# Layer-1 input projection: the first two weight pairs multiplied in plain float32 before the split hi/lo scheme takes over

A Trainium2 kernel in raw Bass, reviewed for correctness before it was run.

## The reference

~~~python
import jax, jax.numpy as jnp
from jax import lax
import numpy as np
D_MODEL = 1024
BATCH = 1
SEQ = 2048
DEPTH = 2
DEC_BATCH = 8
DEC_SEQ = 16
PAST_LEN = 128
CHUNK = 64
N_PAST_CHUNKS = 8
PAST_BAND = N_PAST_CHUNKS * CHUNK
BAND = (N_PAST_CHUNKS + 1) * CHUNK
MIX_WIDTH = 3 * D_MODEL // 4
X_WIDTH = D_MODEL // 4
D_INNER = MIX_WIDTH + X_WIDTH
HD_A = 64
H_A = MIX_WIDTH // HD_A
REL_CLIP = 128
DK_B = 128
DV_B = 128
H_B = MIX_WIDTH // DK_B
H_X = 4
HD_X = X_WIDTH // H_X
N_MEM = 256
N_MIXERS = 2
N_A = (DEPTH + 1) // 2
N_B = DEPTH // 2
D_PROJ = 3 * MIX_WIDTH + X_WIDTH + D_INNER
EPS = 1e-6
NEG = -1e30
F32 = jnp.float32
kernel_name = 'hybrid_streaming_encoder_step'
def rmsnorm(x, g):
    x32 = x.astype(F32)
    y = x32 * lax.rsqrt(jnp.mean(x32 * x32, axis=-1, keepdims=True) + EPS)
    return (y * g.astype(F32)).astype(x.dtype)
def heads(t, h, d):
    return t.reshape(*t.shape[:-1], h, d)
def rel_bias_lookup(table, dist):
    idx = jnp.clip(dist, -REL_CLIP, REL_CLIP) + REL_CLIP
    return table[:, idx].astype(F32)
def band_attn_prompt(q, k, v, table):
    b, t = q.shape[:2]
    nc = t // CHUNK
    qc = q.reshape(b, nc, CHUNK, H_A, HD_A)
    pad = ((0, 0), (N_PAST_CHUNKS, 0), (0, 0), (0, 0), (0, 0))
    kp = jnp.pad(k.reshape(b, nc, CHUNK, H_A, HD_A), pad)
    vp = jnp.pad(v.reshape(b, nc, CHUNK, H_A, HD_A), pad)
    kb = jnp.concatenate([kp[:, j:j + nc] for j in range(N_PAST_CHUNKS + 1)], axis=2)
    vb = jnp.concatenate([vp[:, j:j + nc] for j in range(N_PAST_CHUNKS + 1)], axis=2)
    s = jnp.einsum('bcqhd,bckhd->bchqk', qc, kb).astype(F32) * (HD_A ** -0.5)
    dist = PAST_BAND + jnp.arange(CHUNK)[:, None] - jnp.arange(BAND)[None, :]
    s = s + rel_bias_lookup(table, dist)
    valid = (jnp.arange(BAND) // CHUNK)[None, :] >= (N_PAST_CHUNKS - jnp.arange(nc))[:, None]
    s = jnp.where(valid[None, :, None, None, :], s, NEG)
    p = jax.nn.softmax(s, axis=-1).astype(v.dtype)
    o = jnp.einsum('bchqk,bckhd->bcqhd', p, vb)
    return o.reshape(b, t, MIX_WIDTH)
def band_attn_sample(q, k, v, k_cache, v_cache, table):
    b, s_len = q.shape[:2]
    L = k_cache.shape[1]
    kk = jnp.concatenate([k_cache.astype(k.dtype), k], axis=1)
    vv = jnp.concatenate([v_cache.astype(v.dtype), v], axis=1)
    s = jnp.einsum('bqhd,bkhd->bhqk', q, kk).astype(F32) * (HD_A ** -0.5)
    dist = L + jnp.arange(s_len)[:, None] - jnp.arange(L + s_len)[None, :]
    s = s + rel_bias_lookup(table, dist)
    p = jax.nn.softmax(s, axis=-1).astype(v.dtype)
    o = jnp.einsum('bhqk,bkhd->bqhd', p, vv)
    return o.reshape(b, s_len, MIX_WIDTH)
def hgrn2_inputs(a, b, c, lb):
    q = heads(a, H_B, DK_B).astype(F32)
    z = heads(b, H_B, DK_B).astype(F32)
    i = heads(c, H_B, DV_B).astype(F32)
    lbh = lb.reshape(H_B, DK_B)
    log_f = jnp.logaddexp(jnp.log(lbh), jnp.log1p(-lbh) + jax.nn.log_sigmoid(z))
    k = (1.0 - lbh) * jax.nn.sigmoid(-z)
    return q, k, i, log_f
def hgrn2_block(S, q, k, i, log_f):
    t = q.shape[1]
    A = jnp.cumsum(log_f, axis=1)
    causal = jnp.tril(jnp.ones((t, t), dtype=bool))
    diff = A[:, :, None] - A[:, None, :]
    decay = jnp.exp(jnp.where(causal[None, :, :, None, None], diff, -jnp.inf))
    attn = jnp.einsum('bthk,btshk,bshk->bhts', q, decay, k)
    o = jnp.einsum('bhts,bshv->bthv', attn, i) + jnp.einsum('bthk,bhkv->bthv', q * jnp.exp(A), S)
    a_last = A[:, -1]
    S_new = jnp.exp(a_last)[..., None] * S + jnp.einsum('bshk,bshv->bhkv', k * jnp.exp(a_last[:, None] - A), i)
    return S_new, o
def hgrn2_prompt(q, k, i, log_f):
    b, t = q.shape[:2]
    nb = t // CHUNK
    def to_blocks(u):
        return u.reshape(b, nb, CHUNK, *u.shape[2:]).swapaxes(0, 1)
    S0 = jnp.zeros((b, H_B, DK_B, DV_B), F32)
    S, o = lax.scan(lambda S, xs: hgrn2_block(S, *xs), S0,
                    (to_blocks(q), to_blocks(k), to_blocks(i), to_blocks(log_f)))
    return S, o.swapaxes(0, 1).reshape(b, t, H_B, DV_B)
def hgrn2_out(o, g, dtype):
    o = rmsnorm(o, g.reshape(H_B, DV_B))
    return o.reshape(*o.shape[:-2], MIX_WIDTH).astype(dtype)
def mem_kv(mem, g, w):
    kv = rmsnorm(mem, g) @ w
    return heads(kv[..., :X_WIDTH], H_X, HD_X), heads(kv[..., X_WIDTH:], H_X, HD_X)
def cross_attn(q, mk, mv):
    s = jnp.einsum('bthd,bmhd->bhtm', q, mk.astype(q.dtype)).astype(F32) * (HD_X ** -0.5)
    p = jax.nn.softmax(s, axis=-1).astype(q.dtype)
    o = jnp.einsum('bhtm,bmhd->bthd', p, mv.astype(q.dtype))
    return o.reshape(*o.shape[:-2], X_WIDTH)
def in_proj(x, g, w):
    p = rmsnorm(x, g) @ w
    m = MIX_WIDTH
    return (p[..., :m], p[..., m:2 * m], p[..., 2 * m:3 * m],
            heads(p[..., 3 * m:3 * m + X_WIDTH], H_X, HD_X), p[..., 3 * m + X_WIDTH:])
def out_proj(x, mix_o, xq, mk, mv, gate, w):
    y = jnp.concatenate([mix_o, cross_attn(xq, mk, mv)], axis=-1) * jax.nn.silu(gate)
    return x + y @ w
def setup_inputs(seed: int = 0) -> dict:
    key = jax.random.key(seed)
    ks = jax.random.split(key, 18)
    band_len = min(PAST_BAND, PAST_LEN)
    def nrm(k, shape, s=1.0):
        return s * jax.random.normal(k, shape, F32)
    return {
        'x_prompt': nrm(ks[0], (BATCH, SEQ, D_MODEL)),
        'x_sample': nrm(ks[1], (DEC_BATCH, DEC_SEQ, D_MODEL)),
        'cache_a_k': nrm(ks[2], (N_A, DEC_BATCH, band_len, H_A, HD_A)),
        'cache_a_v': nrm(ks[3], (N_A, DEC_BATCH, band_len, H_A, HD_A)),
        'state_b': nrm(ks[4], (N_B, DEC_BATCH, H_B, DK_B, DV_B), 0.3),
        'cache_mem_k': nrm(ks[5], (DEPTH, DEC_BATCH, N_MEM, H_X, HD_X)),
        'cache_mem_v': nrm(ks[6], (DEPTH, DEC_BATCH, N_MEM, H_X, HD_X)),
        'mem_prompt': nrm(ks[7], (BATCH, N_MEM, D_MODEL)),
        'ln_g': 1.0 + nrm(ks[8], (DEPTH, D_MODEL), 0.02),
        'w_in': nrm(ks[9], (DEPTH, D_MODEL, D_PROJ), D_MODEL ** -0.5),
        'w_out': nrm(ks[10], (DEPTH, D_INNER, D_MODEL), D_INNER ** -0.5),
        'rel_bias_table': nrm(ks[11], (N_A, H_A, 2 * REL_CLIP + 1), 0.5),
        'lower_bounds': nrm(ks[12], (N_B, MIX_WIDTH)),
        'hgrn_norm_g': 1.0 + nrm(ks[13], (N_B, MIX_WIDTH), 0.02),
        'mem_norm_g': 1.0 + nrm(ks[14], (DEPTH, D_MODEL), 0.02),
        'w_mem_kv': nrm(ks[15], (DEPTH, D_MODEL, 2 * X_WIDTH), D_MODEL ** -0.5),
        'final_g': 1.0 + nrm(ks[16], (D_MODEL,), 0.02),
    }
def reference(x_prompt, x_sample, cache_a_k, cache_a_v, state_b, cache_mem_k, cache_mem_v, mem_prompt,
              ln_g, w_in, w_out, rel_bias_table, lower_bounds, hgrn_norm_g, mem_norm_g, w_mem_kv, final_g):
    lb_all = jnp.cumsum(jax.nn.softmax(lower_bounds.astype(F32), axis=0), axis=0)
    lb_all = lb_all - lb_all[:1]
    xp, xs = x_prompt, x_sample
    ak_p, av_p, sb_p, mk_pl, mv_pl, ak_s, av_s, sb_s = [], [], [], [], [], [], [], []
    for l in range(DEPTH):
        j = l // N_MIXERS
        mk_p, mv_p = mem_kv(mem_prompt, mem_norm_g[l], w_mem_kv[l])
        a_p, b_p, c_p, xq_p, g_p = in_proj(xp, ln_g[l], w_in[l])
        a_s, b_s, c_s, xq_s, g_s = in_proj(xs, ln_g[l], w_in[l])
        if l % N_MIXERS == 0:
            k_p, v_p = heads(b_p, H_A, HD_A), heads(c_p, H_A, HD_A)
            o_p = band_attn_prompt(heads(a_p, H_A, HD_A), k_p, v_p, rel_bias_table[j])
            k_s, v_s = heads(b_s, H_A, HD_A), heads(c_s, H_A, HD_A)
            o_s = band_attn_sample(heads(a_s, H_A, HD_A), k_s, v_s, cache_a_k[j], cache_a_v[j], rel_bias_table[j])
            keep = min(PAST_BAND, k_p.shape[1])
            ak_p.append(k_p[:, -keep:])
            av_p.append(v_p[:, -keep:])
            ak_s.append(k_s)
            av_s.append(v_s)
        else:
            S_p, o = hgrn2_prompt(*hgrn2_inputs(a_p, b_p, c_p, lb_all[j]))
            o_p = hgrn2_out(o, hgrn_norm_g[j], xp.dtype)
            S_s, o = hgrn2_block(state_b[j].astype(F32), *hgrn2_inputs(a_s, b_s, c_s, lb_all[j]))
            o_s = hgrn2_out(o, hgrn_norm_g[j], xs.dtype)
            sb_p.append(S_p.astype(xp.dtype))
            sb_s.append(S_s.astype(state_b.dtype))
        xp = out_proj(xp, o_p, xq_p, mk_p, mv_p, g_p, w_out[l])
        xs = out_proj(xs, o_s, xq_s, cache_mem_k[l], cache_mem_v[l], g_s, w_out[l])
        mk_pl.append(mk_p)
        mv_pl.append(mv_p)
    y_prompt = rmsnorm(xp, final_g)
    y_sample = rmsnorm(xs, final_g)
    return (y_prompt, y_sample, jnp.stack(ak_p), jnp.stack(av_p), jnp.stack(sb_p), jnp.stack(mk_pl), jnp.stack(mv_pl),
            jnp.stack(ak_s), jnp.stack(av_s), jnp.stack(sb_s))
_drawn_inputs = setup_inputs
def setup_inputs(seed=0):
    import zlib
    import numpy as np
    out = dict(_drawn_inputs(seed))
    spreads = {}
    factors = {'hgrn_norm_g': 6.024, 'mem_norm_g': 2.773, 'final_g': 2.858}
    for name, (base, spread) in spreads.items():
        noise = np.random.default_rng([zlib.crc32(name.encode()), seed]).standard_normal(out[name].shape)
        drawn = base * np.exp(spread * noise) if base else spread * noise
        out[name] = __import__('jax').numpy.asarray(drawn.astype(out[name].dtype))
    for name, factor in factors.items():
        out[name] = (out[name] * factor).astype(out[name].dtype)
    return out
~~~

## The kernel before

This version passed the check below.

Parts that the change does not touch are left out, as marked.

~~~python
from contextlib import ExitStack
import concourse.bass as bass
from concourse import mybir
F32 = mybir.dt.float32
F32R = mybir.dt.float32r
U32 = mybir.dt.uint32
ALU = mybir.AluOpType
ACT = mybir.ActivationFunctionType
AX_X = mybir.AxisListType.X
P = 128
D = 1024
KD = D // P
SEQ = 2048
NT = SEQ // P
TS = NT
NTOK = SEQ + P
SB, SL = 8, 16
MIX = 768
MG = MIX // P
HA, HD = 12, 64
HX = 4
NMEM = 256
XW = HX * HD
NG = (3 * MIX + XW + D) // P
CHUNK = 64
BAND = 640
CLIP = 128
EPS = 1e-6
DEPTH = 2
BIG = 1e30
GQ, GK, GV, GX, GG = 0, MG, 2 * MG, 3 * MG, 3 * MG + 2
HALF, SHALF = 2 * P, P // 2
PASSES, TERMS, WPAIRS = NT // 4, 7, NG // 2
STEPS = TERMS * WPAIRS
ORDER = [0, 1, 2] + list(range(GG // 2, NG // 2)) + list(range(3, GG // 2))
# ... lines 36 to 42 left out
BLOCKS = [(0, 512), (512, 512), (1024, 384), (1408, 384), (1792, 384)]
NBLK = len(BLOCKS)
def wait(eng, sem, value):
    if not (isinstance(value, int) and value <= 0):
        eng.wait_ge(sem, value)
def counted(eng, value):
    return value if isinstance(value, int) else eng.to_reg(value)
def sweep(eng, first, last, per, body):
    n = (last - first) // per
    for r in range(min(per, last - first)):
        body(first + r, r)
    if n > 1:
        with eng.Fori(1, n) as i:
            for r in range(per):
                body(i * per + (first + r), r)
    for r in range(n * per if n else last - first, last - first):
        body(first + r, r % per)
class Semaphores:
# ... lines 61 to 64 left out
    def __call__(self, name):
        self.held.append(self.ctx.enter_context(self.nc.semaphore(name)))
        return self.held[-1]
    def software(self, name):
        return self._software.enter_context(self.nc.semaphore(name))
# ... lines 70 to 82 left out
class Ahead:
    def __init__(self, sem, name):
        self.sem, self.loads = sem(name), []
    def issue(self, sp):
        for out, src in self.loads:
            sp.dma_start(out, src).then_inc(self.sem, 16)
    def wait(self, eng):
        eng.wait_ge(self.sem, 16 * len(self.loads))
class Keep:
    def __init__(self, sem, sb):
# ... lines 93 to 95 left out
    def borrow(self, nc):
        with ExitStack() as shadow:
            self.wkv = [shadow.enter_context(nc.sbuf_tensor(f"bg_wkvb{i}", [P, 2, 2 * XW], F32)) for i in range(2)]
            self.sq = shadow.enter_context(nc.sbuf_tensor("bg_sq", [P, D], mybir.dt.bfloat16))
    def borrow_more(self, sb_in):
        with ExitStack() as shadow:
            self.wkv += [sb_in(shadow)(f"bg_wkvb{i}", [P, 2, 2 * XW]) for i in (2, 3)]
    def widen(self, eng, ext, ext_row, h):
        eng.wait_ge(self.s_row, 16)
        eng.dma_start(ext[h:h + 1], ext_row[h:h + 1].unsqueeze(1).to_broadcast([1, P, 768])).then_inc(self.s_ext, 16)
class Early:
    COUNT, TILES = 5, [TS, 0, 1, 2, 3]
# ... lines 108 to 129 left out
    def scale(self, nc, dve, t):
        dve.wait_ge(self.s_rs, t + 1)
        nc.vector.tensor_scalar(self.x[t], self.x[t], self.rs[:, t:t + 1], None, ALU.mult).then_inc(self.s_xn, 1)
    def left(self, eng, s_stx):
        eng.wait_ge(self.s_ko, 16 * 5)
        eng.wait_ge(self.s_last, 16)
        for i in range(2):
            eng.wait_ge(s_stx[i], 16 * (NT // 2))
class Opening:
    RING = 5
    SWIDE = 2 * P + P
# ... lines 141 to 189 left out
class Sample:
    STEPS = 4
# ... lines 192 to 239 left out
class Halves:
    SLOTS = TERMS + 2
    SUMS = {0: ((0, 0), (1, 1), ALU.add), 2: ((1, 0), (0, 0), ALU.subtract), 4: ((0, 1), (1, 1), ALU.subtract),
            5: ((0, 0), (0, 1), ALU.add), 6: ((1, 0), (1, 1), ALU.add)}
    PLAIN = {1: (0, 0), 3: (1, 1)}
    def __init__(self, nc, sem, l):
        self.nc, self.l = nc, l
        self.sum, self.hi, self.lo = {}, {}, {}
        self.s_raw, self.s_hi, self.s_lo, self.s_add = (sem(f"x{l}_{n}") for n in ("raw", "hi", "lo", "add"))
    def slot(self, i, sb, shadowed):
        n, l = HALF + (SHALF if i < TERMS else 0), self.l
# ... lines 251 to 264 left out
    def of(self, store, p, j):
        return store[(TERMS * p + j) % self.SLOTS][:, :, 0:self.width(p)]
    def source(self, p, j):
        if p == 0:
            return self.raw0[self.PLAIN[j]][:] if j in self.PLAIN else self.of(self.sum, p, j)
        return self.of(self.sum, p, j) if j == 0 else {1: self.raw[0, 0], 2: self.raw[1, 0], 3: self.raw[1, 1],
                                                       4: self.raw[0, 1], 5: self.raw[0, 0], 6: self.spare}[j]
    MADE = {0: {0: 1, 2: 2, 4: 3, 5: 4, 6: 5}, 1: {0: 1, 6: 2, 2: 3, 5: 4, 4: 5}}
    def add(self, nc, dve, p, j):
        a, b, op = self.SUMS[j]
        raw = self.raw if p else self.raw0
        if p:
            dve.wait_ge(self.s_add, 5 * p + self.MADE[1][j] - 1)
            if j == 5:
                dve.wait_ge(self.s_lo, TERMS * p + 2)
        nc.vector.tensor_tensor(self.source(p, j), raw[a][:], raw[b][:], op).then_inc(self.s_add, 1)
    def high(self, nc, act, p, j):
        if j in self.SUMS:
            act.wait_ge(self.s_add, 5 * p + self.MADE[min(p, 1)][j])
        nc.scalar.copy(self.of(self.hi, p, j), self.source(p, j)).then_inc(self.s_hi, 1)
    def low(self, nc, dve, p, j):
        dve.wait_ge(self.s_hi, TERMS * p + j + 1)
        nc.vector.tensor_tensor(self.of(self.lo, p, j), self.source(p, j), self.of(self.hi, p, j).bitcast(F32),
                                ALU.subtract).then_inc(self.s_lo, 1)
class Terms:
    SUMS = {0: ((0, 0), (1, 1), ALU.add), 1: ((1, 0), (1, 1), ALU.add), 3: ((0, 0), (0, 1), ALU.add),
            5: ((1, 0), (0, 0), ALU.subtract), 6: ((0, 1), (1, 1), ALU.subtract)}
    PLAIN = {2: (1, 1), 4: (0, 0)}
    ON_DVE, ON_POOL = (0, 1, 3), (5, 6)
    def __init__(self, sem, l, w_in, tsum):
        self.l, self.tsum = l, tsum
        self.pairs = w_in[l].rearrange("(k p) (c n) -> c p k n", p=P, n=2 * P)
        self.raw, self.first = [], []
        self.hi, self.lo, self.sum = {}, {}, {}
        self.s_w = [sem.software(f"pj{l}_w{i}") for i in range(2)]
        self.s_dve, self.s_pool, self.s_hi, self.s_lo, self.s_mm = (sem(f"pj{l}_{n}") for n in ("wdve", "wpool", "wh", "wl", "mm"))
        self.s_tst = {j: sem(f"pj{l}_tst{j}") for j in range(TERMS)}
        self.s_tld = [sem(f"pj{l}_tld{j}") for j in range(TERMS)]
    def raws(self, buf, ahead):
        self.raw.append(buf)
        self.first.append(ahead)
        ahead.loads = [(buf[:], self.pairs[ORDER[len(self.raw) - 1]])]
    def term(self, j, sb, shadowed):
        l = self.l
        self.hi[j] = sb(f"pj{l}_wh{j}", [P, 4, P], F32R)
        with ExitStack() as shadow:
            self.sum[j] = shadowed(shadow)(f"pj{l}_wt{j}", [P, 4, P])
        self.lo[j] = sb(f"pj{l}_wl{j}", [P, 4, P], F32R)
    def raw_of(self, c, at):
        r, k = at
        return self.raw[c % 2][:, 4 * k:4 * k + 4, r * P:(r + 1) * P]
    def source(self, step):
        p, c, j = place(step)
        return self.raw_of(c, self.PLAIN[j]) if p == 0 and j in self.PLAIN else self.sum[j][:]
    def loaded(self, eng, c):
        if c < 2:
            self.first[c].wait(eng)
        else:
            eng.wait_ge(self.s_w[c % 2], 16 * (c // 2))
    def summed(self, eng, c, j):
        if j in self.ON_DVE:
            eng.wait_ge(self.s_dve, len(self.ON_DVE) * c + self.ON_DVE.index(j) + 1)
        else:
            eng.wait_ge(self.s_pool, len(self.ON_POOL) * c + self.ON_POOL.index(j) + 1)
    def add(self, nc, eng, step):
        _, c, j = place(step)
        a, b, op = self.SUMS[j]
        self.loaded(eng, c)
        wait(eng, self.s_mm, step - TERMS + 1)
        on, done = (nc.vector, self.s_dve) if j in self.ON_DVE else (nc.gpsimd, self.s_pool)
        on.tensor_tensor(self.sum[j][:], self.raw_of(c, a), self.raw_of(c, b), op).then_inc(done, 1)
    def keep(self, sp, step):
        _, c, j = place(step)
        if j in self.PLAIN:
            self.loaded(sp, c)
        else:
            self.summed(sp, c, j)
        sp.dma_start(self.tsum[c, j], self.source(step)).then_inc(self.s_tst[j], 16)
    def fetch(self, sp, step):
        p, c, j = place(step)
        sp.wait_ge(self.s_mm, step - TERMS + 1)
        if p == 1:
            sp.wait_ge(self.s_tst[j], 16 * (c + 1))
        sp.dma_start(self.sum[j][:], self.tsum[c, j]).then_inc(self.s_tld[j], 16)
    def high(self, nc, act, step):
        p, c, j = place(step)
        if p > 0:
            act.wait_ge(self.s_tld[j], 16 * ((p - 1) * WPAIRS + c + 1))
        elif j in self.PLAIN:
            self.loaded(act, c)
            wait(act, self.s_mm, step - TERMS + 1)
        else:
            self.summed(act, c, j)
        nc.scalar.mul(self.hi[j][:], self.source(step), scale_of(c, self.l)).then_inc(self.s_hi, 1)
    def low(self, nc, dve, step):
        p, c, j = place(step)
        dve.wait_ge(self.s_hi, step + 1)
        if p == 0 and j in self.SUMS:
            dve.wait_ge(self.s_tst[j], 16 * (c + 1))
        nc.vector.scalar_tensor_tensor(out=self.lo[j][:], in0=self.source(step), scalar=scale_of(c, self.l),
                                       in1=self.hi[j][:].bitcast(F32), op0=ALU.mult, op1=ALU.subtract).then_inc(self.s_lo, 1)
class Room:
    WIDE = 2 * (HALF + SHALF)
    def outs(self, l, sb):
        self.out = [sb(f"pj{l}_out{i}", [P, 2, self.WIDE]) for i in range(2)]
        self.sig = sb(f"pj{l}_sig", [P, 2, self.WIDE])
    def sums(self, l, sb):
        self.ss, self.ms, self.rs = (sb(f"pj{l}_{n}", [P, 4 * (PASSES - 1)]) for n in ("ss", "ms", "rs"))
class Chain:
    def __init__(self, eng, sem):
        self.eng, self.sem, self.n = eng, sem, 0
    def __call__(self, ins):
        self.n += 1
        ins.then_inc(self.sem, 1)
        self.eng.wait_ge(self.sem, self.n)
def hybrid_encoder(nc, x_prompt, x_sample, cache_a_k, cache_a_v, state_b, cache_mem_k, cache_mem_v, mem_prompt,
                   ln_g, w_in, w_out, rel_bias_table, lower_bounds, hgrn_norm_g, mem_norm_g, w_mem_kv, final_g,
                   y_prompt, y_sample, a_k_prompt, a_v_prompt, b_state_prompt, mem_k_prompt, mem_v_prompt,
                   a_k_sample, a_v_sample, b_state_sample):
    top = ExitStack()
    with top, nc.allow_non_contiguous_dma(reason="channel vectors onto partitions, and the small bias table"):
        def dram(name, shape):
            return nc.dram_tensor(name, shape, F32, kind="Internal").ap()
        def sb_in(ctx):
            return lambda name, shape, dt=F32: ctx.enter_context(nc.sbuf_tensor(name, shape, dt))
        def sb_far_in(ctx):
            return lambda name, shape, dt=F32: ctx.enter_context(nc.sbuf_tensor(name, shape, dt, side="right"))
        def ps_in(ctx):
            return lambda name, shape, dt=F32: ctx.enter_context(nc.psum_tensor(name, shape, dt))
# ... lines 394 to 481 left out
def begin(nc, sem, sb_in, ps_in, v, x, w, x_of, keep):
# ... lines 483 to 485 left out
    RING, PIECES, PER = 3, 8, 2
    order = [TS, 0, "m0", "m1", 1, 2, 3]
    S_ALL = len(order)
    s_in = [sem(f"bg_in{i}") for i in range(RING)]
    HELD = [0, 1, 2, 3, 0, 1, 0, 1]
# ... lines 491 to 502 left out
    LAST = S_ALL - 1
# ... lines 504 to 509 left out
    with ExitStack() as ctx:
# ... lines 511 to 518 left out
        TP = [[ps(f"bg_tp{i}{h}", [P, 512]) for h in range(2)] for i in range(2)]
        KV = [ps(f"bg_kv{i}", [P, 512]) for i in range(4)]
        with nc.Block() as block:
# ... lines 522 to 570 left out
            def _(act):
# ... lines 572 to 592 left out
                for s in range(S_ALL):
# ... lines 594 to 598 left out
                    if s == LAST:
                        act.wait_ge(x.s_raw, x.evacuated)
                        for j in range(4):
                            x.high(nc, act, 0, j)
                            w.high(nc, act, j)
                            if j == 0:
                                values(0)
                        x.high(nc, act, 0, 4)
                        x.high(nc, act, 0, 5)
                keys(0)
                values(1)
# ... lines 610 to 742 left out
def project(nc, l, sem, ps_in, v, x, w, x_of, proj, keep, room, early, samp, opening):
    ident, g_ln, neg_half = v["ident"], v["g_ln"], v["neg_half"]
    ALL, TILES = PASSES * STEPS, 4 * (PASSES - 1)
    s_cp, s_cb, s_sig, s_post = (sem(f"pj{l}_{n}") for n in ("cp", "cb", "sig", "post"))
    s_mm = w.s_mm
    s_st = samp.s_store if l else opening.s_st
    s_st2 = samp.s_store2 if l else None
# ... lines 750 to 752 left out
    TURNS = [(0, 0), (1, 0), (2, 0), (0, 1), (3, 1), (4, 1), (3, 0), (4, 0), (1, 1), (2, 1)]
    ON_ACT = [(2, 0), (4, 1), (4, 0), (2, 1)]
    if l:
        x.evacuated = 8
    RAWS, TURNED = x.evacuated, len(TURNS) * l
# ... lines 758 to 765 left out
    COUNT = {plain: 0, gate: 1, forget: 2}
# ... lines 767 to 771 left out
    def each(q):
        return COUNT[kind_of(q % WPAIRS)]
    def gates_stored(q):
        return 16 * sum(1 + 2 * (i < WPAIRS) for i in range(q) if kind_of(i % WPAIRS) == forget)
    def stored(q):
        return 16 * sum(1 + 2 * (i < WPAIRS) for i in range(q % 2, q + 1, 2))
    with ExitStack() as ctx:
        ps = ps_in(ctx)
        if room is None:
            room, sb = Room(), v["sb_in"](ctx)
            with ExitStack() as shadow:
                room.last = v["sb_in"](shadow)(f"pj{l}_sig_last", [P, 2, room.WIDE])
            room.nat = [sb(f"pj{l}_nat{i}", [P, D]) for i in range(2)]
            room.outs(l, sb)
            room.junk = sb(f"pj{l}_junk", [P, D], mybir.dt.bfloat16)
            room.sums(l, sb)
        WIDE, nat, out, sig, junk, ss, ms, rs = (
            room.WIDE, room.nat, room.out, room.sig, room.junk, room.ss, room.ms, room.rs)
        sigs = [sig] * (PASSES - 1) + [sig if l else room.last]
        B1, B3, B4 = (ps(f"pj{l}_acc{i}", [P, 512]) for i in (1, 3, 4))
        B52, B76 = (ps(f"pj{l}_acc{i}", [P, 2, 512]) for i in (52, 76))
        TP = ps(f"pj{l}_tp", [P, 512])
        SPACE = [B1[:], B3[:], B4[:], B52[:, 0], B52[:, 1], B76[:, 0], B76[:, 1], TP[:]]
        BANK = [B1[:], B52[:, 1], B4[:], B52[:, 0], B3[:], B76[:, 1], B76[:, 0]]
        def halves(q, row, h, step):
            p = q // WPAIRS
            n = x.width(p)
            at = SHALF if p else 0
            return bass.AP(out[q % 2][:].tensor, row * WIDE + (HALF + SHALF if h else at),
                           [[2 * WIDE, P], [WIDE * (step != "across") + (HALF + SHALF - at) * (step != "down"), 2], [1, n]])
        def half(q, row, h):
            return halves(q, row, h, "down")[:, 0]
        def twice(a, n):
            return a.unsqueeze(1).to_broadcast([P, 2, n])
        def row_of(q, row):
            p = q // WPAIRS
            return slice(0, WIDE) if p == 0 else slice(SHALF, SHALF + 2 * HALF)
        if not l:
            opening.stores = [stored(PASSES * WPAIRS - 2 + i) for i in range(2)]
        with nc.Block() as block:
            @block.sync
            def _(sp):
                def store(q):
                    p, c = divmod(q, WPAIRS)
                    if kind_of(c) == plain:
# ... lines 817 to 830 left out
                def load_sample(c, j):
                    tok = slice(SEQ, NTOK)
                    if (c, j) == (1, 2):
                        for i in range(2):
                            sp.wait_ge(s_st[i], stored(WPAIRS - 2 + i))
                        sp.wait_ge(s_st2, gates_stored(WPAIRS))
                        sp.wait_ge(x.s_lo, TERMS * PASSES)
                        sp.wait_ge(s_tp, TURNED + 2 * TILES)
                        sp.wait_ge(s_mm, STEPS * (PASSES - 1))
                    for at, buf, src, s_in in (((1, 2), samp.q, proj[GQ:GQ + MG, :, tok], samp.s_ld),
                                               ((1, 5), samp.f, proj[GK:GK + MG, :, tok], samp.s_ld),
# ... lines 842 to 850 left out
                def load_band(c, j):
                    if (c, j) == (2, 2):
                        for i in range(2):
                            sp.wait_ge(s_st[i], stored(WPAIRS - 2 + i))
                        sp.wait_ge(x.s_lo, TERMS * PASSES)
                        sp.wait_ge(s_mm, STEPS * (PASSES - 1))
                    if 1 < c < 9 and j in (2, 5):
                        opening.load(sp, v, l, 2 * (c - 2) + j // 4)
# ... lines 859 to 870 left out
                w.keep(sp, 5)
                w.keep(sp, 6)
                for t in range(ALL + 2 * TERMS):
                    step = t - 1 + TERMS
                    if t >= 1 and STEPS <= step < ALL:
                        w.fetch(sp, step)
                    step = t - 3 + TERMS
                    if t >= 3 and step < STEPS:
                        w.keep(sp, step)
                    if t >= 9 and (t - 9) % TERMS == 0 and pair(t - 9) < PASSES * WPAIRS and not each(pair(t - 9)):
                        store(pair(t - 9))
                    if t >= 11 and (t - 11) % TERMS == 0 and pair(t - 11) < PASSES * WPAIRS and each(pair(t - 11)):
                        store(pair(t - 11))
                    if l and place(t)[0] == PASSES - 1:
                        load_sample(*place(t)[1:])
                    if not l and place(t)[0] == PASSES - 1:
                        load_band(*place(t)[1:])
            @block.gpsimd
            def _(pool):
                def load_raw(c):
                    pool.wait_ge(w.s_dve, len(w.ON_DVE) * (c - 1))
                    pool.wait_ge(w.s_pool, len(w.ON_POOL) * (c - 1))
                    pool.wait_ge(w.s_lo, TERMS * (c - 2) + 5)
                    for j in w.PLAIN:
                        pool.wait_ge(w.s_tst[j], 16 * (c - 1))
                    pool.dma_start(w.raw[c % 2][:], w.pairs[ORDER[c]]).then_inc(w.s_w[c % 2], 16)
                def load_tile(i):
                    if i == 0 and l:
                        pool.wait_ge(s_tp, TURNED)
                    wait(pool, s_tp, TURNED + 2 * (i - 1) if i > 1 else 0)
                    pool.dma_start(nat[i % 2][:], x_of(4 + i)).then_inc(s_in[i % 2], 16)
                if l:
                    early.left(pool, v["s_stx"])
                for j in w.ON_POOL:
                    w.add(nc, pool, j)
                for t in range(ALL):
                    step = t - 1 + TERMS
                    if t >= 1 and step < STEPS and step % TERMS in w.ON_POOL:
                        w.add(nc, pool, step)
                    p, c, j = place(t)
                    if l == 0 and (p, c, j) == (PASSES - 1, 4, 0):
                        pool.wait_ge(s_rs, TILES)
                        pool.wait_ge(s_xn, TILES)
                        pool.wait_ge(s_post, before((PASSES - 1) * WPAIRS))
                        opening.blank(nc)
# ... lines 916 to 925 left out
            def _(act):
                def copy(step):
                    q, j = divmod(step, TERMS)
                    n = x.width(q // WPAIRS)
                    act.wait_ge(s_mm, step + 1)
                    if j == 0:
                        if q >= 2:
                            act.wait_ge(s_st[q % 2], stored(q - 2))
                        nc.scalar.copy(halves(q, 0, 0, "both"), twice(BANK[0][:, 0:n], n)).then_inc(s_cp, 1)
                    else:
                        row, h = (1, 0) if j == 1 else (0, 1)
                        nc.scalar.copy(half(q, row, h), BANK[j][:, 0:n]).then_inc(s_cp, 1)
                def sigmoid(q, row):
                    cols, sig = row_of(q, row), sigs[q // WPAIRS]
# ... lines 940 to 953 left out
                def evacuate(i, kh):
                    p, r = divmod(i, 4)
                    act.wait_ge(s_tp, TURNED + 2 * i + kh + 1)
                    act.wait_ge(x.s_lo, TERMS * (p + 1))
                    for k in range(4):
                        ins = nc.scalar.mul(x.raw[kh, r // 2][:, k, (r % 2) * P:(r % 2 + 1) * P], TP[:, k * P:(k + 1) * P],
                                            g_ln[:, l, 4 * kh + k:4 * kh + k + 1])
                        ins.then_inc(x.s_raw, 1) if k == 3 else None
                def first_half(n):
                    i, kh = TURNS[n]
                    act.wait_ge(s_tp, n + 1)
                    for k in range(4):
                        ins = nc.scalar.mul(x.raw0[kh, (i - 1) // 2][:, k, place_of(i)], SPACE[n % 8][:, k * P:(k + 1) * P],
                                            g_ln[:, l, 4 * kh + k:4 * kh + k + 1])
                    ins.then_inc(s_rawa, 1)
                if l == 0:
                    w.high(nc, act, 4)
                    act.wait_ge(x.s_raw, x.evacuated)
                    x.high(nc, act, 0, 6)
                    w.high(nc, act, 5)
                    w.high(nc, act, 6)
                else:
                    early.left(act, v["s_stx"])
                    for n in range(len(TURNS)):
                        if TURNS[n] in ON_ACT:
                            first_half(n)
                    act.wait_ge(s_rawa, len(ON_ACT))
                    for j in range(TERMS):
                        x.high(nc, act, 0, j)
                        w.high(nc, act, j)
                for t in range(ALL + 2 * TERMS):
                    if l == 0 and STEPS <= t < STEPS + TERMS * HA and t % TERMS == 2:
                        keep.widen(act, v["ext"], v["ext_row"], (t - STEPS) // TERMS)
                    if t >= 1 and t - 1 < ALL and (t - 1) % TERMS in (0, 1, 3):
                        copy(t - 1)
                    step = t - 2 + TERMS
                    if t >= 2 and step < STEPS:
                        w.high(nc, act, step)
                    step = t - 3 + TERMS
                    if STEPS <= step < ALL:
                        w.high(nc, act, step)
                    for row, lag in ((1, 8), (0, 9)):
                        q, r = divmod(t - lag, TERMS)
                        if r == 0 and 0 <= q < PASSES * WPAIRS and each(q):
                            sigmoid(q, row)
                    p, c, j = place(t)
                    if p < PASSES - 1:
                        if c in (1, 3, 5, 7) and j == 1:
                            square(4 * p + c // 2)
                        if c in (2, 4, 6, 8) and j == 3:
                            evacuate(4 * p + c // 2 - 1, 0)
                        if c in (3, 5, 7, 9) and j == 0:
                            evacuate(4 * p + c // 2 - 1, 1)
                        if (c, j) in ((9, 6), (10, 2)):
                            x.high(nc, act, p + 1, c - 9)
                        for at, term in ((2, 2), (3, 3), (4, 4), (5, 5), (6, 6)):
                            if (c, j) == (WPAIRS - 1, at):
                                act.wait_ge(s_mm, STEPS * (p + 1) - TERMS + term - 1)
                                x.high(nc, act, p + 1, term)
                    if l and p == PASSES - 1 and j == 5 and 6 <= c < 6 + samp.STEPS:
                        samp.carry(nc, act, c - 5)
            @block.vector
            def _(dve):
                def combine(step):
                    q, j = divmod(step, TERMS)
                    n = x.width(q // WPAIRS)
                    dve.wait_ge(s_mm, step + 1)
                    if j == 2:
                        dve.wait_ge(s_cp, 3 * q + 2)
                        to, what, op = halves(q, 0, 0, "down"), twice(BANK[2][:, 0:n], n), ALU.add
                    if j == 3:
                        dve.wait_ge(s_cp, 3 * q + 3)
                        dve.wait_ge(s_cb, 4 * q + 1)
                        to, what, op = halves(q, 0, 0, "both"), B52[:, :, 0:n], ALU.subtract
                    if j == 4:
                        dve.wait_ge(s_cb, 4 * q + 2)
                        to, what, op = halves(q, 0, 1, "down"), twice(BANK[4][:, 0:n], n), ALU.add
                    if j == 6:
                        dve.wait_ge(s_cb, 4 * q + 3)
                        to, what, op = halves(q, 0, 0, "both"), B76[:, :, 0:n], ALU.add
                    nc.vector.tensor_tensor(to, to, what, op).then_inc(s_cb, 1)
                def gated(q, row):
# ... lines 1036 to 1046 left out
                def first_half(n):
                    i, kh = TURNS[n]
                    dve.wait_ge(s_tp, n + 1)
                    turned = SPACE[n % 8].rearrange("p (k n) -> p k n", n=P)
                    gain = g_ln[:, l, 4 * kh:4 * kh + 4].unsqueeze(2)
                    if i == 0:
                        for h, at in enumerate((0, HALF)):
                            nc.vector.tensor_tensor(x.raw0[kh, h][:, :, at:at + SHALF], turned[:, :, h * SHALF:(h + 1) * SHALF],
                                                    gain.to_broadcast([P, 4, SHALF]), ALU.mult).then_inc(x.s_raw, 1)
                    else:
                        nc.vector.tensor_tensor(x.raw0[kh, (i - 1) // 2][:, :, place_of(i)], turned, gain.to_broadcast([P, 4, P]), ALU.mult
                                                ).then_inc(x.s_raw, 1)
                if l == 0:
                    w.low(nc, dve, 4)
                    x.add(nc, dve, 0, 6)
                    x.low(nc, dve, 0, 6)
                    w.low(nc, dve, 5)
                    w.low(nc, dve, 6)
                else:
                    early.left(dve, v["s_stx"])
                    for n in (0, 1, 3, 4):
                        first_half(n)
                    dve.wait_ge(x.s_raw, 6)
                    dve.wait_ge(s_rawa, 2)
                    x.add(nc, dve, 0, 0)
                    w.add(nc, dve, 0)
                    first_half(6)
                    first_half(8)
                    w.add(nc, dve, 1)
                    w.add(nc, dve, 3)
                    x.low(nc, dve, 0, 0)
                    dve.wait_ge(x.s_raw, 8)
                    dve.wait_ge(s_rawa, len(ON_ACT))
                    x.add(nc, dve, 0, 2)
                    w.low(nc, dve, 0)
                    x.low(nc, dve, 0, 1)
                    w.low(nc, dve, 1)
                    x.low(nc, dve, 0, 2)
                    x.add(nc, dve, 0, 4)
                    w.low(nc, dve, 2)
                    x.low(nc, dve, 0, 3)
                    w.low(nc, dve, 3)
                    x.add(nc, dve, 0, 5)
                    x.low(nc, dve, 0, 4)
                    w.low(nc, dve, 4)
                    x.add(nc, dve, 0, 6)
                    x.low(nc, dve, 0, 5)
                    w.low(nc, dve, 5)
                    x.low(nc, dve, 0, 6)
                    w.low(nc, dve, 6)
                for t in range(ALL + 2 * TERMS):
                    if t >= 1 and t - 1 < ALL and (t - 1) % TERMS in (2, 3, 4, 6):
                        combine(t - 1)
                    step = t - 1 + TERMS
                    if t >= 1 and step < STEPS and step % TERMS in w.ON_DVE:
                        w.add(nc, dve, step)
                    step = t - 5 + TERMS
                    if t >= 5 and step < STEPS:
                        w.low(nc, dve, step)
                    step = t - 4 + TERMS
                    if STEPS <= step < ALL:
                        w.low(nc, dve, step)
                    for row, lag in ((1, 9), (0, 10)):
                        q, r = divmod(t - lag, TERMS)
                        if r == 0 and 0 <= q < PASSES * WPAIRS and each(q):
                            gated(q, row)
                    p, c, j = place(t)
                    if p < PASSES - 1:
                        i = 4 * p + c // 2
                        if c in (1, 3, 5, 7) and j == 3:
                            dve.wait_ge(s_sq, i + 1)
                            nc.vector.tensor_scalar(ms[:, i:i + 1], ss[:, i:i + 1], 1.0 / D, EPS, ALU.mult, ALU.add).then_inc(s_ms, 1)
                        if c in (1, 3, 5, 7) and j == 6:
                            dve.wait_ge(s_rs, i + 1)
                            nc.vector.tensor_scalar(nat[i % 2][:], nat[i % 2][:], rs[:, i:i + 1], None, ALU.mult).then_inc(s_xn, 1)
                        for at, term in (((9, 4), 0), ((10, 0), 6), ((10, 5), 2), ((11, 5), 5), ((12, 1), 4)):
                            if (c, j) == at:
                                dve.wait_ge(x.s_raw, RAWS + 8 * (p + 1))
                                if l == 0 and p == 0 and term == 0:
                                    dve.wait_ge(keep.s_out, 128)
# ... lines 1127 to 1141 left out
            def _(pe):
# ... lines 1143 to 1148 left out
                        pe.wait_ge(s_rawa, len(ON_ACT))
                    for k in range(4):
                        at = (4 * kh + k) * P
                        ins = nc.tensor.transpose(TP[:, k * P:(k + 1) * P], nat[i % 2][:, at:at + P], ident[:])
                    ins.then_inc(s_tp, 1)
                def first_turn(n):
                    i, kh = TURNS[n]
                    pe.wait_ge(early.s_xn, i + 1)
                    if n == 8:
                        pe.wait_ge(x.s_raw, 2)
                    if n == 9:
                        pe.wait_ge(x.s_raw, 3)
                    for k in range(4):
                        at = (4 * kh + k) * P
                        ins = nc.tensor.transpose(SPACE[n % 8][:, k * P:(k + 1) * P], early.x[i][:, at:at + P], ident[:])
                    ins.then_inc(s_tp, 1)
                if l:
                    for n in range(len(TURNS)):
                        first_turn(n)
                for step in range(ALL):
                    p, c, j = place(step)
                    q, n = pair(step), x.width(p)
                    pe.wait_ge(w.s_lo, step + 1)
                    if c == 0:
                        pe.wait_ge(x.s_lo, TERMS * p + j + 1)
                    if j == 0 or j == 3:
                        wait(pe, s_cp, 3 * (q - 1) + (1 if j == 0 else 3))
                    if q and j:
                        pe.wait_ge(s_cb, 4 * (q - 1) + (2, 1, 2, 3, 4, 4)[j - 1])
                    for k in range(4):
                        for i, (a, y) in enumerate(((w.hi, x.hi), (w.lo, x.hi), (w.hi, x.lo))):
                            ins = nc.tensor.matmul(BANK[j][:, 0:n], a[j][:, k], x.of(y, p, j)[:, k],
                                                   start=(k == 0 and i == 0), stop=(k == 3 and i == 2))
                    ins.then_inc(s_mm, 1)
                    if p < PASSES - 1 and c in (2, 4, 6, 8) and j in (1, 5):
                        turn(4 * p + c // 2 - 1, j // 4)
class Next:
    MASKED, BLK = 6, P // 4
    def __init__(self, sem, sb):
        self.q, self.f, self.k = (sb(f"hg_{n}", [P, MIX]) for n in ("q", "f", "k"))
        self.vT = sb("hg_vT", [P, MG, P])
        self.gate = sb("hg_gate", [P, KD, P])
        self.xq = sb("hg_xq", [P, 2, P])
        self.masks = sb("hg_masks", [P, self.MASKED, P])
        self.own = sb("hg_own", [P, self.MASKED, self.BLK])
        self.s_ldt, self.s_ldv, self.s_ldq, self.s_ldg = (sem(f"hg_{n}") for n in ("ldt", "ldv", "ldq", "ldg"))
    @staticmethod
    def cols(proj, g, n, t):
        return proj[g:g + n, :, t * P:(t + 1) * P].rearrange("g p n -> p g n")
    def load_values(self, sp, proj, t):
        sp.dma_start(self.vT[:], self.cols(proj, GV, MG, t)).then_inc(self.s_ldv, 16)
    def load_queries(self, sp, proj, t):
        sp.dma_start(self.xq[:], self.cols(proj, GX, 2, t)).then_inc(self.s_ldq, 16)
# ... lines 1202 to 1208 left out
def sample_mix(nc, sem, sb_in, sb_far_in, ps_in, v, o_s, woh, wol, samp, ahead):
    ident, proj, seqmask, neg_half = v["ident"], v["proj"], v["seqmask"], v["neg_half"]
    l, LEVELS, QUADS, QR, H3 = 1, 5, 4, 32, MG // 2
    OWN, ROWS = 5, [4, 5, 6, 7, 0, 1, 2, 3]
# ... lines 1213 to 1222 left out
    with ExitStack() as ctx:
# ... lines 1224 to 1244 left out
        XA = ps("sm_X", [P, 4 * 512])
        X = [XA[:, 512 * i:512 * (i + 1)] for i in range(4)]
        TP = [ps(f"sm_TP{i}", [P, 512]) for i in range(2)]
        OB = ps("sm_OB", [P, 1024])
# ... lines 1249 to 1583 left out
def prompt_band(nc, l, sem, sb_in, sb_far_in, ps_in, v, early, opening):
    ident, proj, mem_kT, mem_v, seqmask = (v[n] for n in ("ident", "proj", "mem_kT", "mem_v", "seqmask"))
    PAIRS, RING, LOW = KD, Opening.RING, 3
    TILES = NT + 1
    U_ALL = TILES * PAIRS
    XP, QUADS, QR = HX // 2, 4, 32
    SWIDE = Opening.SWIDE
    FIRST = (6, 0, 7, 1, 2, 3, 4, 5)
# ... lines 1592 to 1606 left out
    with ExitStack() as ctx:
# ... lines 1608 to 1635 left out
        SC = [ps(f"pb_SC{h}", [P, 1024]) for h in range(2)]
        TP = ps("pb_TP", [P, 1024])
        OB = ps("pb_OB", [P, 512])
        OP = ps("pb_OP", [P, 512])
# ... lines 1640 to 1643 left out
        KEYS = [own, late, [opening.k2], [own[0]], [late[0]], [vspare[:, 0]], [own[0]], [late[0]]]
        VALS = [[vspare[:, 0], vspare[:, 1]], [vspare[:, 2], kspare], [opening.v2], [own[1]], [late[1]], [vspare[:, 1]],
                [vspare[:, 2]], [own[1]]]
        TURN = [OP[:], SC[0][:, 512:1024], SC[1][:, 512:1024]]
# ... lines 1648 to 1680 left out
        with nc.Block() as block:
# ... lines 1682 to 2044 left out
            def _(dve):
# ... lines 2046 to 2065 left out
                def inverse(u):
                    at = 2 * (u % 2)
                    dve.wait_ge(s_exp, 2 * u + 2)
                    nc.vector.reciprocal(rs[:, at:at + 2], tot[:, at:at + 2]).then_inc(s_rs, 1)
                def high(u, h):
                    T, p = step(u)
                    n = tiles_of(T, p)
# ... lines 2073 to 2134 left out
                for u in range(U_ALL):
                    T, p = step(u)
                    high(u, 0)
                    inverse(u)
                    if p % 4 == 0 and u:
                        low_part(T - 1 if p == 0 else T, 1 - p // 4)
                    if u + 1 < U_ALL:
                        low_min(u + 1, 0)
                    high(u, 1)
                    if u + 1 < U_ALL:
                        low_min(u + 1, 1)
# ... lines 2146 to 2247 left out
def prompt_hgrn(nc, l, sem, sb_in, ps_in, v, o_s, woh, wol, ahead):
    ident, proj, mem_kT, mem_v, neg_half = (v[n] for n in ("ident", "proj", "mem_kT", "mem_v", "neg_half"))
    LEVELS, MASKED, STEPS, CHUNKS, LATE, BLK = 8, Next.MASKED, 7, 2 * KD, 11, Next.BLK
    JOBS = NT + 1
# ... lines 2252 to 2265 left out
    with ExitStack() as ctx:
# ... lines 2267 to 2290 left out
        SC = [ps(f"hg_SC{i}", [P, 512]) for i in range(3)]
        TP = ps("hg_TP", [P, 1024])
        OB = [ps(f"hg_OB{i}", [P, 512]) for i in range(2)]
        OP = ps("hg_OP", [P, 512])
        GROUPS = (0, 1, 2, 6, 3, 4, 5, 7)
# ... lines 2296 to 2316 left out
        with nc.Block() as block:
# ... lines 2318 to 2397 left out
            N_INIT = 3
# ... lines 2399 to 2827 left out
_INS = ['x_prompt', 'x_sample', 'cache_a_k', 'cache_a_v', 'state_b', 'cache_mem_k', 'cache_mem_v', 'mem_prompt',
        'ln_g', 'w_in', 'w_out', 'rel_bias_table', 'lower_bounds', 'hgrn_norm_g', 'mem_norm_g', 'w_mem_kv', 'final_g']
_OUTS = [(1, 2048, 1024), (8, 16, 1024), (1, 1, 512, 12, 64), (1, 1, 512, 12, 64), (1, 1, 6, 128, 128),
         (2, 1, 256, 4, 64), (2, 1, 256, 4, 64), (1, 8, 16, 12, 64), (1, 8, 16, 12, 64), (1, 8, 6, 128, 128)]
def kernel(**inputs):
# ... lines 2833 to 2838 left out
    for name in _INS:
        a = _np.ascontiguousarray(inputs[name])
        arrays[f"in_{name}_dram"] = a
        args.append(nc.dram_tensor(f"in_{name}_dram", a.shape, _mybir.dt.from_np(a.dtype), kind="ExternalInput").ap())
    for i, shape in enumerate(_OUTS):
        args.append(nc.dram_tensor(f"out_{i}_dram", shape, F32, kind="ExternalOutput").ap())
# ... lines 2845 to 2848 left out
~~~

## The change

The second layer's projection cannot start its matmuls until activations and weights have been split into float32r high and low parts. The change runs the first `2 * TERMS` steps of that layer as single float32 products straight from `w.source(step)` and `x.source(0, j)`, so the PE starts as soon as the sums exist. Most of the activation splits move into the main loop, and the weight splits for the first two pairs disappear. Semaphore targets are shifted by `whole`, and the transpose banks in `SPACE` are reordered so that early accumulators are evacuated first.

~~~diff
--- before.py
+++ after.py
@@ -292,8 +292,9 @@
     PLAIN = {2: (1, 1), 4: (0, 0)}
     ON_DVE, ON_POOL = (0, 1, 3), (5, 6)
     def __init__(self, sem, l, w_in, tsum):
         self.l, self.tsum = l, tsum
+        self.whole = 2 * TERMS * l
         self.pairs = w_in[l].rearrange("(k p) (c n) -> c p k n", p=P, n=2 * P)
         self.raw, self.first = [], []
         self.hi, self.lo, self.sum = {}, {}, {}
         self.s_w = [sem.software(f"pj{l}_w{i}") for i in range(2)]
@@ -330,8 +331,10 @@
         _, c, j = place(step)
         a, b, op = self.SUMS[j]
         self.loaded(eng, c)
         wait(eng, self.s_mm, step - TERMS + 1)
+        if TERMS <= step < self.whole + TERMS:
+            eng.wait_ge(self.s_tst[j], 16 * c)
         on, done = (nc.vector, self.s_dve) if j in self.ON_DVE else (nc.gpsimd, self.s_pool)
         on.tensor_tensor(self.sum[j][:], self.raw_of(c, a), self.raw_of(c, b), op).then_inc(done, 1)
     def keep(self, sp, step):
         _, c, j = place(step)
@@ -357,9 +360,9 @@
             self.summed(act, c, j)
         nc.scalar.mul(self.hi[j][:], self.source(step), scale_of(c, self.l)).then_inc(self.s_hi, 1)
     def low(self, nc, dve, step):
         p, c, j = place(step)
-        dve.wait_ge(self.s_hi, step + 1)
+        dve.wait_ge(self.s_hi, step + 1 - self.whole)
         if p == 0 and j in self.SUMS:
             dve.wait_ge(self.s_tst[j], 16 * (c + 1))
         nc.vector.scalar_tensor_tensor(out=self.lo[j][:], in0=self.source(step), scalar=scale_of(c, self.l),
                                        in1=self.hi[j][:].bitcast(F32), op0=ALU.mult, op1=ALU.subtract).then_inc(self.s_lo, 1)
@@ -790,9 +793,9 @@
         sigs = [sig] * (PASSES - 1) + [sig if l else room.last]
         B1, B3, B4 = (ps(f"pj{l}_acc{i}", [P, 512]) for i in (1, 3, 4))
         B52, B76 = (ps(f"pj{l}_acc{i}", [P, 2, 512]) for i in (52, 76))
         TP = ps(f"pj{l}_tp", [P, 512])
-        SPACE = [B1[:], B3[:], B4[:], B52[:, 0], B52[:, 1], B76[:, 0], B76[:, 1], TP[:]]
+        SPACE = [B76[:, 0], B76[:, 1], B1[:], B52[:, 1], B4[:], B52[:, 0], TP[:], B3[:]]
         BANK = [B1[:], B52[:, 1], B4[:], B52[:, 0], B3[:], B76[:, 1], B76[:, 0]]
         def halves(q, row, h, step):
             p = q // WPAIRS
             n = x.width(p)
@@ -889,9 +892,12 @@
             def _(pool):
                 def load_raw(c):
                     pool.wait_ge(w.s_dve, len(w.ON_DVE) * (c - 1))
                     pool.wait_ge(w.s_pool, len(w.ON_POOL) * (c - 1))
-                    pool.wait_ge(w.s_lo, TERMS * (c - 2) + 5)
+                    if TERMS * (c - 2) < w.whole:
+                        pool.wait_ge(w.s_mm, TERMS * (c - 2) + 5)
+                    else:
+                        pool.wait_ge(w.s_lo, TERMS * (c - 2) + 5 - w.whole)
                     for j in w.PLAIN:
                         pool.wait_ge(w.s_tst[j], 16 * (c - 1))
                     pool.dma_start(w.raw[c % 2][:], w.pairs[ORDER[c]]).then_inc(w.s_w[c % 2], 16)
                 def load_tile(i):
@@ -977,18 +983,19 @@
                     for n in range(len(TURNS)):
                         if TURNS[n] in ON_ACT:
                             first_half(n)
                     act.wait_ge(s_rawa, len(ON_ACT))
-                    for j in range(TERMS):
-                        x.high(nc, act, 0, j)
-                        w.high(nc, act, j)
+                    x.high(nc, act, 0, 0)
+                    x.high(nc, act, 0, 1)
                 for t in range(ALL + 2 * TERMS):
                     if l == 0 and STEPS <= t < STEPS + TERMS * HA and t % TERMS == 2:
                         keep.widen(act, v["ext"], v["ext_row"], (t - STEPS) // TERMS)
                     if t >= 1 and t - 1 < ALL and (t - 1) % TERMS in (0, 1, 3):
                         copy(t - 1)
+                    if l and 1 < t < TERMS:
+                        x.high(nc, act, 0, t)
                     step = t - 2 + TERMS
-                    if t >= 2 and step < STEPS:
+                    if t >= 2 and w.whole <= step < STEPS:
                         w.high(nc, act, step)
                     step = t - 3 + TERMS
                     if STEPS <= step < ALL:
                         w.high(nc, act, step)
@@ -1072,37 +1079,26 @@
                     w.add(nc, dve, 0)
                     first_half(6)
                     first_half(8)
                     w.add(nc, dve, 1)
-                    w.add(nc, dve, 3)
-                    x.low(nc, dve, 0, 0)
                     dve.wait_ge(x.s_raw, 8)
                     dve.wait_ge(s_rawa, len(ON_ACT))
                     x.add(nc, dve, 0, 2)
-                    w.low(nc, dve, 0)
-                    x.low(nc, dve, 0, 1)
-                    w.low(nc, dve, 1)
-                    x.low(nc, dve, 0, 2)
+                    w.add(nc, dve, 3)
                     x.add(nc, dve, 0, 4)
-                    w.low(nc, dve, 2)
-                    x.low(nc, dve, 0, 3)
-                    w.low(nc, dve, 3)
                     x.add(nc, dve, 0, 5)
-                    x.low(nc, dve, 0, 4)
-                    w.low(nc, dve, 4)
                     x.add(nc, dve, 0, 6)
-                    x.low(nc, dve, 0, 5)
-                    w.low(nc, dve, 5)
-                    x.low(nc, dve, 0, 6)
-                    w.low(nc, dve, 6)
                 for t in range(ALL + 2 * TERMS):
                     if t >= 1 and t - 1 < ALL and (t - 1) % TERMS in (2, 3, 4, 6):
                         combine(t - 1)
                     step = t - 1 + TERMS
                     if t >= 1 and step < STEPS and step % TERMS in w.ON_DVE:
                         w.add(nc, dve, step)
+                    if l and TERMS <= t + 1 < 2 * TERMS:
+                        dve.wait_ge(s_mm, t + 2 - TERMS)
+                        x.low(nc, dve, 0, t + 1 - TERMS)
                     step = t - 5 + TERMS
-                    if t >= 5 and step < STEPS:
+                    if t >= 5 and w.whole <= step < STEPS:
                         w.low(nc, dve, step)
                     step = t - 4 + TERMS
                     if STEPS <= step < ALL:
                         w.low(nc, dve, step)
@@ -1167,16 +1163,28 @@
                         first_turn(n)
                 for step in range(ALL):
                     p, c, j = place(step)
                     q, n = pair(step), x.width(p)
-                    pe.wait_ge(w.s_lo, step + 1)
-                    if c == 0:
-                        pe.wait_ge(x.s_lo, TERMS * p + j + 1)
+                    if step < w.whole:
+                        if j in w.PLAIN:
+                            w.loaded(pe, c)
+                        else:
+                            w.summed(pe, c, j)
+                        if c == 0 and j in x.SUMS:
+                            pe.wait_ge(x.s_add, x.MADE[0][j])
+                    else:
+                        pe.wait_ge(w.s_lo, step + 1 - w.whole)
+                        if c == (w.whole // TERMS if p == 0 else 0):
+                            pe.wait_ge(x.s_lo, TERMS * p + j + 1)
                     if j == 0 or j == 3:
                         wait(pe, s_cp, 3 * (q - 1) + (1 if j == 0 else 3))
                     if q and j:
                         pe.wait_ge(s_cb, 4 * (q - 1) + (2, 1, 2, 3, 4, 4)[j - 1])
                     for k in range(4):
+                        if step < w.whole:
+                            ins = nc.tensor.matmul(BANK[j][:, 0:n], w.source(step)[:, k], x.source(0, j)[:, k],
+                                                   start=(k == 0), stop=(k == 3))
+                            continue
                         for i, (a, y) in enumerate(((w.hi, x.hi), (w.lo, x.hi), (w.hi, x.lo))):
                             ins = nc.tensor.matmul(BANK[j][:, 0:n], a[j][:, k], x.of(y, p, j)[:, k],
                                                    start=(k == 0 and i == 0), stop=(k == 3 and i == 2))
                     ins.then_inc(s_mm, 1)
~~~

## The check

The check is the build for the chip, then a run in the instruction-level simulator with its race detector on. The run must end, and the outputs must be finite and agree with the reference within bounds. The ways it can end:

A. it passes
B. a data race: two accesses to the same memory (SBUF, PSUM or DRAM) that nothing orders, a PSUM bank conflict among them
C. a semaphore race: a wait that different increments can meet, or an increment or clear that is not ordered with a wait and can change what the wait sees
D. deadlock or hang: instructions wait on each other for ever, whether the build finds the cycle, the simulator stops, or the run times out
E. NaN or inf turns up in an output or on the way
F. wrong values: finite, but they differ from the reference by more than the check allows
G. a read of memory that was never written or still holds another tile's data, or an access out of bounds
H. the build refuses the kernel: no space, an operand or instruction that the hardware rules do not allow, or a check of the builder such as low-precision accumulation
I. the chip stops the program with an error

## The review, before the run

With `place(step)` in pass, pair, term order, layer 1 has `whole` = 14: steps 0–6 are pair 0 and steps 7–13 are pair 1, both plain float32. Layer 0 has `whole` = 0 and keeps its old behaviour: the new range in `add` is empty and the offsets vanish.

**Least trusted: `x.low` in the DVE loop.**
- In `Terms.term`, `sum[j]` is allocated in an `ExitStack` that closes before `lo[j]` is allocated, so the two share bytes. `low` there waits on `s_tst` for this reason.
- `Halves.slot` takes the same `shadowed` argument. Its body is left out, but `x.low` subtracts naturally in place. The new `s_mm` wait before it has a purpose only if `x.lo[j]` overwrites something the PE reads.
- The new code is `dve.wait_ge(s_mm, t + 2 - TERMS)` then `x.low(nc, dve, 0, t + 1 - TERMS)`, for t = 6..12. With j = t − 6 it waits for `s_mm >= j + 1`, meaning step j of pair 0.
- Pair 1 also has `step < w.whole`, so step 7 + j reads `x.source(0, j)` again. For j in 0, 2, 4, 5, 6 that is `x.sum[j]`.
- Concretely, at t = 6 DVE has passed `combine(4)` (`s_mm >= 5`) and may write `x.lo[0]`. Step 7 waits only for `s_dve >= 4` (the weight add at t = 1) and `s_cp >= 1`. Nothing orders its read against that write.
- The target needed is `TERMS + j + 1 = t + 2`. That would not deadlock: steps 7..13 wait only for pair 1's raw load and for earlier adds, copies and combines.
- In practice DVE can be ahead of the PE here, so pair 1 could also multiply residuals instead of sums.

**PSUM banks.**
- Step 0 writes B1, now `SPACE[2]`, evacuated by ACT as turn 2. `x.add(0, 0)` follows `s_rawa >= 2` and `s_raw >= 6`, and the PE waits for its `s_add`. Turns 0–5 are therefore clear.
- Steps 1, 2 and 3 use the banks of turns 3, 4 and 5, which are clear by then.
- Steps 4, 5 and 6 use the banks of turns 7, 9 and 8. They wait for `s_add` 3, 4 and 5, which follow `s_rawa >= 4` and `s_raw >= 8`.
- Turns 8 and 9 reuse `SPACE[0]` and `SPACE[1]` after `s_raw` 2 and 3, which match DVE's order. Turn 6 uses TP, separate from the early accumulators.

**Weight sums and raw buffers.**
- `add` now waits for `s_tst[j] >= 16 * c` on steps 7–20, replacing the wait the skipped `low` supplied. The matching `keep` is issued early enough, and the next store cannot start before the add.
- `load_raw(2)` waits for `s_mm >= 5` and `load_raw(3)` for `s_mm >= 12`: the plain terms' last readers, steps 4 and 11. `load_raw(4)` waits for `s_lo >= 5`, which is step 18.

**Counts.**
- The first `w.high` and `w.low` are step 14, so `step + 1 - whole` is right for `s_hi` and `s_lo` in every pass.
- Each plain step still increments `s_mm` once, after the `continue` loop.
- `x.high` makes seven increments, two before the loop and five at t = 2..6. Pair 2 waits for `x.s_lo >= j + 1`.

**Raw activations.** `evacuate` waits for `s_tp` from a transpose issued after step 15. The Trainium skill's TensorE page ("TensorE: Matmul & The Clock Gate") says matmuls complete in program order, so steps 8 and 10 have finished with `raw0`.

**Shapes and numerics.** Operands are float32 [128,128] and [128,320], within one bank. The plain path omits `scale_of`. Pairs 0 and 1 of layer 1 are HGRN queries, which the reference does not scale, so 1 is the likely value. No deadlock was found.

Chances: A 10%, B 79%, C 2%, D 2%, E 0.5%, F 4%, G 1.5%, H 0.5%, I 0.5%.

Forecast: B.

## The result

The version failed with a semaphore race.

~~~text
SemaphoreRace: Pool (I-22309) waits for semaphore $158 pj1_tst2 >= 16, which can be met by SP (I-21243) (incremented it to 16) and also by SP (I-21255) (incremented it to 32): on hardware the wait may pass after either.
~~~

## The repair

A later version passed the same check. Against the failing version:

~~~diff
--- before.py
+++ after.py
@@ -334,18 +334,20 @@
         wait(eng, self.s_mm, step - TERMS + 1)
         if TERMS <= step < self.whole + TERMS:
             eng.wait_ge(self.s_tst[j], 16 * c)
         on, done = (nc.vector, self.s_dve) if j in self.ON_DVE else (nc.gpsimd, self.s_pool)
         on.tensor_tensor(self.sum[j][:], self.raw_of(c, a), self.raw_of(c, b), op).then_inc(done, 1)
     def keep(self, sp, step):
         _, c, j = place(step)
         if j in self.PLAIN:
             self.loaded(sp, c)
+            if TERMS <= step < self.whole + TERMS:
+                sp.wait_ge(self.s_tst[j], 16 * c)
         else:
             self.summed(sp, c, j)
         sp.dma_start(self.tsum[c, j], self.source(step)).then_inc(self.s_tst[j], 16)
     def fetch(self, sp, step):
         p, c, j = place(step)
         sp.wait_ge(self.s_mm, step - TERMS + 1)
         if p == 1:
             sp.wait_ge(self.s_tst[j], 16 * (c + 1))
         sp.dma_start(self.sum[j][:], self.tsum[c, j]).then_inc(self.s_tld[j], 16)
@@ -1087,21 +1089,21 @@
                     x.add(nc, dve, 0, 4)
                     x.add(nc, dve, 0, 5)
                     x.add(nc, dve, 0, 6)
                 for t in range(ALL + 2 * TERMS):
                     if t >= 1 and t - 1 < ALL and (t - 1) % TERMS in (2, 3, 4, 6):
                         combine(t - 1)
                     step = t - 1 + TERMS
                     if t >= 1 and step < STEPS and step % TERMS in w.ON_DVE:
                         w.add(nc, dve, step)
-                    if l and TERMS <= t + 1 < 2 * TERMS:
-                        dve.wait_ge(s_mm, t + 2 - TERMS)
-                        x.low(nc, dve, 0, t + 1 - TERMS)
+                    if TERMS < t <= w.whole:
+                        dve.wait_ge(s_mm, t)
+                        x.low(nc, dve, 0, t - TERMS - 1)
                     step = t - 5 + TERMS
                     if t >= 5 and w.whole <= step < STEPS:
                         w.low(nc, dve, step)
                     step = t - 4 + TERMS
                     if STEPS <= step < ALL:
                         w.low(nc, dve, step)
                     for row, lag in ((1, 9), (0, 10)):
                         q, r = divmod(t - lag, TERMS)
                         if r == 0 and 0 <= q < PASSES * WPAIRS and each(q):
~~~

## Which parts matter

Each of these was run through the same check:

- only the part of the repair at lines 343 to 343 (from `else:`) of the failing version: failed with a data race ("RaceCondition: Single-core race (core 0) / WRITE(x1_lo0) without proper synchronization with prior op READ(x1_sum0) which is PE instruction #8994, but this WRITE is only synchronized with PE instructions through #8985. / Prior Instruction I-26338 :  PE Matmult wait:S[pj1_cp]>=1 out=[dt.float32@pj1_acc1_set:[[512, 128], [1, 320]]] in=[dt.float32@x1_sum0_set:[[1280, 128], [1, 320]], dt.float32@pj1_wt0_set:[[512, 128], [1, 128]]] start_tensor_calc=True stop_tensor_calc=False tile_size=(128, 128) tile_position=(0, 0) ")
- only the part of the repair at lines 1096 to 1098 (from `if l and TERMS <= t + 1 < 2 * TERMS:`) of the failing version: failed with a semaphore race, as before

## Why

**The fault.** Terms 2 and 4 are `PLAIN`: they have no sum. `keep` stores them straight from the raw weight buffer after only `self.loaded(sp, c)`, and each store adds 16 to `s_tst[j]`. Taking `place(step)` in pass, pair, term order, `s_tst[2]` reaches 16 with step 2 (pair 0) and 32 with step 9 (pair 1).

Pool's `load_raw` waits on that semaphore with `pool.wait_ge(w.s_tst[j], 16 * (c - 1))`. For c = 2 the target is 16. The wait protects `raw[0]`, which the step 2 store still reads and which pair 2 is about to overwrite. It means "store 2 is done" only if store 9 cannot add its 16 first.

In the failing version nothing makes store 9 wait for store 2. Pair 1's raw buffer comes from the early load, so `loaded(sp, 1)` does not depend on Pool's wait. The two SP commands just before it, `keep` for steps 7 and 8, wait on `summed`. Those sums now wait for `s_tst[0] >= 16` and `s_tst[1] >= 16`, stores of earlier terms. Both stores on `s_tst[2]` can therefore be in flight at once, and the message names exactly that pair of increments, to 16 and to 32.

**Why the change exposed it.** Before, DVE's prologue ran `w.low` for steps 0 to 6 ahead of the loop. For terms 5 and 6, `low` waited on stores that follow store 2 on SP. The add for step 7, and so SP's `keep` for step 7 and then step 9, came after those waits.

Skipping `low` for the first 14 steps removed this indirect order. The new wait in `add` replaced it only for terms that have a sum. That the checker credited the old order through later stores on the same queue is an inference from the earlier pass. The printed text does not state its rule.

**The repair.** In `keep`, SP now waits `sp.wait_ge(self.s_tst[j], 16 * c)` for `TERMS <= step < self.whole + TERMS`. For plain terms these are steps 9, 11, 16 and 18. Store 9 is issued only after store 2 has finished, so 16 can come from one store alone. This is a cure, not a silencing: it orders the two transfers. The range ends at step 20; by hand count, `w.low`, back from step 14, orders pair 3's plain stores as before, by the same inferred route through later stores.

**What the partial runs decide.** With only the `keep` part, the semaphore race is gone and a data race appears: `WRITE(x1_lo0)` against a PE `READ(x1_sum0)`. The PE instruction waits `S[pj1_cp]>=1` and uses `pj1_wt0`. That matches step 7, pair 1, term 0, whose count is 3·(1 − 1) + 1 = 1. With only the DVE part, the semaphore race remains.

So there are two independent faults, and both parts are needed. The DVE part moves `x.low` to t = 8..14 with `dve.wait_ge(s_mm, t)`. For j = t − 8 that is `s_mm >= TERMS + j + 1`, after pair 1's last read of term j. It plays no part in removing the reported message.

**Not settled.** Whether `s_tst[4]` would have been reported next is not run. By the same count, the waits ahead of store 11 are on `s_tst[0]`, `s_tst[1]` and `s_tst[3]`, in term order all earlier stores than store 4.

## On a chip

Yes, by the Trainium skill's DMA page ("DMA: Bandwidth & Descriptors"): with two DMAs in flight on one semaphore, early engine completions of the second can fill the count before the first has landed. Pool could then overwrite `raw[0]` while the pair 0 store still reads it, leaving wrong weights in `tsum` for the later passes. Whether the timing allows this on a chip is not run.

## The review in hindsight

The review named a real fault, but not the one that stops the check first. The race its `x.low` analysis found is confirmed, for term 0, by the run of the `keep` part alone, and the repair uses its target `TERMS + j + 1`. It chose B and gave C 2%.

The step that went wrong is: "The matching `keep` is issued early enough, and the next store cannot start before the add." That holds only for terms with a sum. Terms 2 and 4 are in `PLAIN`, and their branch in `keep` waits only on `self.loaded(sp, c)`.

The review also treated the new wait in `add` as "replacing the wait the skipped `low` supplied". It did not ask what else the old `low` waits ordered. It checked `load_raw(2)` against `s_mm` but passed over the loop three lines below, `for j in w.PLAIN:` with `16 * (c - 1)`.

Listing the first two increments of `s_tst[2]` and asking what holds the second until the first is done would have shown the gap.

## What to carry to other kernels

When a change removes a wait, list everything it ordered indirectly, including transfers on other semaphores that later commands in the same stream relied on. For every DMA semaphore reused over trips and waited for trip by trip, name what keeps trip n + 1's transfer from starting before trip n's has completed, and do it for each branch of the issuing code. Finding one fault does not end the search: here a data race stood behind a semaphore race, and each needed its own repair.
